# A change to a kernel

A Trainium2 kernel in Tile. Each change is traced through the code before it is run; then its result is given, and at the end why.

## The inputs

From the reference program:

~~~python
D_MODEL = 1024
BATCH = 1
SEQ = 256
DEPTH = 2
EPS = 1e-6
MIX_WIDTH = 512
N_BRANCH = 4
RET_HEADS = 4
RET_DK = MIX_WIDTH // RET_HEADS
RET_DV = MIX_WIDTH // RET_HEADS
RET_CHUNK = 128
ROPE_BASE = 10000.0
CONV_CH = MIX_WIDTH
CONV_WIDTH = 31
GMLP_CH = MIX_WIDTH
GMLP_GROUPS = 4
GMLP_GROUP_CH = GMLP_CH // GMLP_GROUPS
GMLP_CHUNK = 128
SWA_HEADS = 8
SWA_KV_HEADS = 2
SWA_GROUP = SWA_HEADS // SWA_KV_HEADS
SWA_HEAD_DIM = MIX_WIDTH // SWA_HEADS
SWA_WINDOW = 128
SWA_BLOCK = 128
REL_BUCKETS = 32
REL_MAX_DIST = 128
D_FF = ((8 * D_MODEL + 3 * 256 - 1) // (3 * 256)) * 256
RET_COLS = 4 * MIX_WIDTH
CONV_COLS = 2 * CONV_CH
GMLP_COLS = 2 * GMLP_CH
SWA_COLS = (SWA_HEADS + 2 * SWA_KV_HEADS) * SWA_HEAD_DIM
GATE_COLS = N_BRANCH * D_MODEL
IN_COLS = RET_COLS + CONV_COLS + GMLP_COLS + SWA_COLS + GATE_COLS
IN_SPLITS = [RET_COLS, RET_COLS + CONV_COLS, RET_COLS + CONV_COLS + GMLP_COLS,
             RET_COLS + CONV_COLS + GMLP_COLS + SWA_COLS]
~~~

The reference program's inputs, by name, type and shape:

~~~text
x: float32 [1, 256, 1024]
rel_bias: float32 [32, 8]
norm1_g: float32 [2, 1024]
w_in: float32 [2, 1024, 8960]
ret_gn_g: float32 [2, 512]
conv_w: float32 [2, 31, 1, 512]
conv_b: float32 [2, 512]
conv_ln_g: float32 [2, 512]
conv_ln_b: float32 [2, 512]
gmlp_ln_g: float32 [2, 512]
gmlp_ln_b: float32 [2, 512]
gmlp_ws: float32 [2, 4, 128, 128]
gmlp_bs: float32 [2, 4, 128]
swa_q_g: float32 [2, 64]
swa_k_g: float32 [2, 64]
swa_sinks: float32 [2, 8]
w_branch: float32 [2, 4, 512, 1024]
w_out: float32 [2, 1024, 1024]
norm2_g: float32 [2, 1024]
w_ffn_in: float32 [2, 1024, 5632]
w_ffn_out: float32 [2, 2816, 1024]
~~~

## The kernel

This version passes the check below. Parts that the changes do not touch are left out, as marked.

~~~python
import math
from contextlib import ExitStack
import concourse.bass as bass
import concourse.tile as tile
from concourse import mybir
from concourse._compat import with_exitstack
F32 = mybir.dt.float32
F32R = mybir.dt.float32r
AF = mybir.ActivationFunctionType
ALU = mybir.AluOpType
PSUM = bass.MemoryType.PSUM
DRAM = bass.MemoryType.DRAM
P = 128
D = 1024
T = 2
L = 2
W = 512
D_FF = 2816
TAPS = 31
EPS = 1e-6
NEG = -1e30
# ... lines 22 to 25 left out
FF_CHUNKS = (512, 512, 512, 512, 512, 256)
UNIT = 2048
C_QG, C_KG, C_CB, C_LG, C_LB, C_GB, C_SK, C_CW = 0, 1, 2, 6, 10, 14, 18, 26
NCOLS = C_CW + 4 * TAPS
K_COS, K_SIN, K_DEC, K_TRI = 0, 256, 512, 2048
NCONST = 2176
def unit_plan():
    plan = []
    def cols(mat, c0):
        plan.append((mat, 0, c0, 4, 512))
        plan.append((mat, 512, c0, 4, 512))
# ... lines 37 to 45 left out
    for n in range(2):
        cols("w_out", n * 512)
    def ff_in(j):
        for base in (0, D_FF):
            if FF_CHUNKS[j] == 512:
                cols("w_ffn_in", base + j * 512)
            else:
                plan.append(("w_ffn_in", 0, base + j * 512, 8, 256))
    def ff_out(j):
        for r in range(0, FF_CHUNKS[j], 256):
            plan.append(("w_ffn_out", j * 512 + r, 0, 2, 1024))
    ff_in(0)
    for j in range(1, len(FF_CHUNKS)):
        ff_in(j)
        ff_out(j - 1)
    ff_out(len(FF_CHUNKS) - 1)
    return plan
PLAN = unit_plan()
NU = len(PLAN)
class Kernel:
    def __init__(self, ctx, tc, a, out):
        self.tc, self.nc, self.a, self.out = tc, tc.nc, a, out
        pool = lambda name, **k: ctx.enter_context(tc.tile_pool(name=name, **k))
# ... lines 69 to 75 stand in the diff
        self.acc = pool("acc", bufs=4, space=PSUM)
        self.mid = pool("mid", bufs=4, space=PSUM)
        self.dr = pool("dr", bufs=1, space=DRAM)
        self.units = {}
        self.next_load = 0
    def load(self, i):
        nc = self.nc
        l, u = divmod(i, NU)
        _, _, _, kb, n = PLAN[u]
        raw = self.raw.tile([P, UNIT], F32, tag="raw", name="raw")
        nc.sync.dma_start(out=raw, in_=self.a["wu"][l, u])
        halves = []
        for s in range(2):
            h = self.hl.tile([P, UNIT // 2], F32R, tag="h", name="wh")
            lo = self.hl.tile([P, UNIT // 2], F32R, tag="l", name="wl")
            src = raw[:, s * 1024 : (s + 1) * 1024]
            nc.scalar.copy(h, src)
            nc.vector.tensor_tensor(out=lo, in0=src, in1=h.bitcast(F32), op=ALU.subtract)
            halves.append((h, lo))
        self.units[i] = (halves, kb, n)
    def ahead(self, upto):
        while self.next_load < min(upto, L * NU):
            with self.tc.high_priority(offset=HP):
                self.load(self.next_load)
            self.next_load += 1
    def take(self, n):
        i = self.pos
        self.pos += n
        self.ahead(self.pos + LOOK)
        return [self.units.pop(i + k) for k in range(n)]
    def mm(self, ps, act, k, unit, uk, n0, n, start, stop):
        nc = self.nc
        halves, kb, width = unit
        per = kb // 2
        h, lo = halves[uk // per]
        c = (uk % per) * width + n0
        hs, ls = h[:, c : c + n], lo[:, c : c + n]
        xh, xl = act[:, 0, k, :], act[:, 1, k, :]
        nc.tensor.matmul(ps, xh, hs, start=start, stop=False)
        nc.tensor.matmul(ps, xh, ls, start=False, stop=False)
        nc.tensor.matmul(ps, xl, hs, start=False, stop=stop)
    def cols(self, act, t, units, ps, k0=0, last=8):
        n = units[0][2]
        k = k0
        for u in units:
            for uk in range(u[1]):
                self.mm(ps[:, :n], act[t], k, u, uk, 0, n, k == 0, k == last - 1)
                k += 1
    def bank(self, pool=None, tag="mid"):
        return (pool or self.mid).tile([P, 512], F32, tag=tag, name=tag)
    def abank(self):
        return self.bank(self.acc, "acc")
# ... lines 128 to 134 stand in the diff
            self.nc.tensor.transpose(ps[:, b * P : (b + 1) * P], src[:, b * P : (b + 1) * P], self.ident)
        return ps
    def split(self, dst, k0, src, scale):
        nc = self.nc
        h, lo = dst[:, 0, k0 : k0 + 4, :], dst[:, 1, k0 : k0 + 4, :]
        s = src.rearrange("p (k m) -> p k m", k=4)
        nc.scalar.activation(h, s, AF.Copy, scale=scale)
        if scale == 1.0:
            nc.vector.tensor_tensor(out=lo, in0=s, in1=h.bitcast(F32), op=ALU.subtract)
        else:
            nc.vector.scalar_tensor_tensor(
                out=lo, in0=s, scalar=scale, in1=h.bitcast(F32), op0=ALU.mult, op1=ALU.subtract
            )
    def rsqrt(self, out, v):
        n = v.shape[1]
        self.nc.gpsimd.tensor_tensor(out=out, in0=v, in1=self.nhalf[:, :n], op=ALU.pow)
    def act_tile(self, t):
# ... lines 152 to 161 stand in the diff
            nc.scalar.activation(
                hn[n], x[:, n * 512 : (n + 1) * 512], AF.Square, scale=1.0 / 32.0, accum_out=ms[:, n : n + 1]
            )
        nc.vector.tensor_scalar(
            out=ms[:, 2:3], in0=ms[:, 0:1], scalar1=ms[:, 1:2], scalar2=EPS, op0=ALU.add, op1=ALU.add
        )
        self.rsqrt(ms[:, 3:4], ms[:, 2:3])
        for n in range(2):
            s = slice(n * 512, (n + 1) * 512)
# ... lines 171 to 181 stand in the diff
        self.x = [cp.tile([P, D], F32, name=f"x{t}") for t in range(T)]
# ... lines 183 to 192 stand in the diff
        nc, cp, a = self.nc, self.cp, self.a
        c = cp.tile([P, NCONST], F32, name="const")
        self.const = c
# ... lines 196 to 238 stand in the diff
        X = mybir.AxisListType.X
        nc.vector.tensor_reduce(out=ms[:, 0:8], in_=junk.rearrange("p (h d) -> p h d", d=64), axis=X, op=ALU.add)
        nc.vector.tensor_reduce(out=ms[:, 8:10], in_=jk.rearrange("p (h d) -> p h d", d=64), axis=X, op=ALU.add)
        nc.vector.tensor_scalar(out=ms, in0=ms, scalar1=EPS, scalar2=None, op0=ALU.add)
# ... lines 243 to 249 stand in the diff
            in1=rs[:, 0:8].rearrange("p (v j) -> p v j", v=2).unsqueeze(3).broadcast_to([P, 2, 4, 64]),
            op=ALU.mult,
        )
        nc.vector.tensor_tensor(
            out=kn.rearrange("p (v d) -> p v d", v=2),
            in0=pskv[:, 0:P].rearrange("p (v d) -> p v d", v=2),
            in1=rs[:, 8:10].unsqueeze(2).broadcast_to([P, 2, 64]),
# ... lines 257 to 262 stand in the diff
        qT = self.work("swqT")
        nc.scalar.copy(qT, pq)
        nc.vector.tensor_scalar(
            out=self.skT[:, t * P : (t + 1) * P], in0=pk[:, :P], scalar1=self.derived[:, 0:1], scalar2=None, op0=ALU.mult
        )
        self.sqT[t] = qT
    def swa_soft(self, t):
# ... lines 270 to 272 left out
        sc = self.b8.tile([P, 8, nk], F32, tag="b8", name="sc")
        mx = self.small("mx", 8)
        qT = self.sqT[t]
        for j0 in (0, 2):
            banks = [self.bank() for _ in range(2)]
# ... lines 278 to 284 left out
            for j in (j0, j0 + 1):
                for v in range(2):
                    h = 4 * v + j
                    nc.vector.tensor_tensor_reduce(
                        out=sc[:, h, :], in0=banks[v][:, (j - j0) * nk : (j - j0 + 1) * nk],
                        in1=self.bias[:, h, b0:256], scale=1.0, scalar=NEG,
                        op0=ALU.add, op1=ALU.max, accum_out=mx[:, h : h + 1],
                    )
        nm = self.small("nm", 8)
        sk = self.col[:, C_SK : C_SK + 8]
        nc.vector.tensor_tensor(out=mx, in0=mx, in1=sk, op=ALU.max)
        nc.vector.tensor_scalar(out=nm, in0=mx, scalar1=-1.0, scalar2=None, op0=ALU.mult)
        es = self.small("es", 8)
        nc.vector.tensor_tensor(out=es, in0=sk, in1=mx, op=ALU.subtract)
        nc.scalar.activation(es, es, AF.Exp)
        den = self.small("den", 8)
        for h in range(8):
            nc.scalar.activation(
                sc[:, h, :], sc[:, h, :], AF.Exp, bias=nm[:, h : h + 1], accum_out=den[:, h : h + 1]
            )
# ... lines 305 to 311 stand in the diff
            for h0 in (0, 4):
                ps = self.bank()
                for h in range(h0, h0 + 4):
                    nc.tensor.transpose(
# ... lines 316 to 321 stand in the diff
            for kb in range(t + 1):
                nc.tensor.matmul(
                    po[:, h * 64 : (h + 1) * 64], pT[:, kb, h, :], self.sv[:, kb, v * 64 : (v + 1) * 64],
                    start=(kb == 0), stop=(kb == t),
                )
        y = self.work("swy")
        nc.vector.tensor_tensor(
# ... lines 329 to 344 stand in the diff
        if k0 == 0:
            self.ca = self.cp.tile([P, 4, T * P], F32, tag="ca", name="ca")
            for c in range(4):
                nc.scalar.activation(
                    self.ca[:, c, :], self.uT[:, c, TAPS - 1 : TAPS - 1 + T * P], AF.Identity,
                    scale=w[:, c, TAPS - 1 : TAPS], bias=self.derived[:, 1 + c : 2 + c],
                )
        for k in range(k0, min(k1, TAPS - 1)):
            for c in range(4):
                nc.vector.scalar_tensor_tensor(
                    out=self.ca[:, c, :], in0=self.uT[:, c, k : k + T * P], scalar=w[:, c, k : k + 1],
                    in1=self.ca[:, c, :], op0=ALU.mult, op1=ALU.add,
                )
    def layer_stats(self, src, eps, groups=1):
        nc = self.nc
        st = self.small("bst", 6 * groups)
        mv = self.small("bmv", 2 * groups)
        n = src.shape[1] // groups
        for g in range(groups):
            nc.vector.bn_stats(out=st[:, 6 * g : 6 * g + 6], in_=src[:, g * n : (g + 1) * n])
            nc.vector.bn_aggr(out=mv[:, 2 * g : 2 * g + 2], in_=st[:, 6 * g : 6 * g + 6])
        mvv = mv.rearrange("p (g c) -> p g c", c=2)
        rs = self.small("rs", 2 * groups)
        nc.vector.tensor_scalar(out=rs[:, :groups], in0=mvv[:, :, 1], scalar1=eps, scalar2=None, op0=ALU.add)
        self.rsqrt(rs[:, groups:], rs[:, :groups])
        return mvv, rs[:, groups:]
    def normed(self, dst, src, mvv, rs, groups):
        nc = self.nc
        nb = self.small("nb", groups)
        nc.vector.scalar_tensor_tensor(
            out=nb, in0=mvv[:, :, 0], scalar=-1.0, in1=rs, op0=ALU.mult, op1=ALU.mult
        )
        n = src.shape[1] // groups
        for g in range(groups):
            nc.scalar.activation(
# ... lines 380 to 386 stand in the diff
            nc.tensor.transpose(ps[:, c * P : (c + 1) * P], self.ca[:, c, t * P : (t + 1) * P], self.ident)
# ... lines 388 to 393 stand in the diff
            s = slice(c * P, (c + 1) * P)
            nc.scalar.activation(
                z[:, s], ps2[:, s], AF.Identity,
                scale=self.col[:, C_LG + c : C_LG + c + 1], bias=self.col[:, C_LB + c : C_LB + c + 1],
# ... lines 398 to 405 stand in the diff
        r1, r2 = self.work("r1"), self.work("r2")
        v = ps.rearrange("p (h d) -> p h d", h=4)
        nc.vector.tensor_tensor(out=r1.rearrange("p (h d) -> p h d", h=4), in0=v, in1=cos, op=ALU.mult)
        r2v = r2.rearrange("p (h d) -> p h d", h=4)
        for half in range(2):
            o = half * 64
            s = sin[:, o : o + 64].unsqueeze(1).broadcast_to([P, 4, 64])
            nc.vector.tensor_tensor(
# ... lines 414 to 421 stand in the diff
        g = self.work("rg")
        nc.scalar.activation(th, ps, AF.Tanh, scale=0.5)
        nc.vector.scalar_tensor_tensor(out=g, in0=th, scalar=1.0, in1=ps, op0=ALU.add, op1=ALU.mult)
        nc.vector.tensor_tensor(out=g, in0=g, in1=self.rows[:, 0, :], op=ALU.mult)
        self.rg[t] = g
    def ret_scores(self):
        nc = self.nc
        qT, kT = self.rqk[:, 0], self.rqk[:, 1]
        self.rs = self.b8.tile([P, 4, 384], F32, tag="b8", name="rsc")
        for h in range(4):
            ps = self.bank()
            nc.tensor.matmul(ps[:, 0:256], kT[:, h, 0:P], qT[:, h, :], start=True, stop=True)
# ... lines 434 to 440 stand in the diff
            o = ps[:, h * P : (h + 1) * P]
            vs = slice(h * P, (h + 1) * P)
            if t == 0:
                nc.tensor.matmul(o, self.rs[:, h, 0:P], self.rv[0][:, vs], start=True, stop=True)
            else:
                nc.tensor.matmul(o, self.rs[:, h, P : 2 * P], self.rv[0][:, vs], start=True, stop=False)
                nc.tensor.matmul(o, self.rs[:, h, 2 * P : 3 * P], self.rv[1][:, vs], start=False, stop=True)
        mvv, rs = self.layer_stats(ps, EPS, 4)
# ... lines 449 to 455 stand in the diff
        nc.scalar.activation(s, ps, AF.Square, scale=math.sqrt(0.044715))
        nc.vector.scalar_tensor_tensor(out=s, in0=s, scalar=1.0, in1=ps, op0=ALU.add, op1=ALU.mult)
        nc.scalar.activation(s, s, AF.Tanh, scale=math.sqrt(2.0 / math.pi))
        nc.vector.scalar_tensor_tensor(out=z, in0=s, scalar=1.0, in1=ps, op0=ALU.add, op1=ALU.mult)
        return z
    def gm_v(self, t, ps):
        nc = self.nc
        v = self.gelu2(ps, "gv")
        mvv, rs = self.layer_stats(v, 4.0 * EPS)
        nc.vector.tensor_scalar(
            out=v, in0=v, scalar1=mvv[:, 0, 0:1], scalar2=rs[:, 0:1], op0=ALU.subtract, op1=ALU.mult
        )
# ... lines 468 to 474 stand in the diff
            s = slice(g * P, (g + 1) * P)
            nc.tensor.matmul(ps[:, s], self.ws[:, g, :], self.gv[t][:, s], start=True, stop=True)
        for g in range(4):
            s = slice(g * P, (g + 1) * P)
            nc.vector.scalar_tensor_tensor(
# ... lines 480 to 562 stand in the diff
            ps = self.chunk(hT)
            for t in range(T):
                th[t, n] = self.work("gth")
                self.nc.scalar.activation(th[t, n], ps[t], AF.Tanh, scale=0.5)
# ... lines 567 to 701 stand in the diff
def hybrid_trunk(ctx: ExitStack, tc: tile.TileContext, a, out):
    Kernel(ctx, tc, a, out).run()
def shape_constants():
    import numpy as np
# ... lines 706 to 720 left out
    tri = (idx[None, :] >= idx[:, None]).astype(np.float64)
    const = np.concatenate([cos2, sin2, dec.reshape(P, -1), tri], 1).astype(np.float32)
# ... lines 723 to 728 left out
    hot = ((np.arange(32)[:, None] == bucket[None, :]) & valid[None, :]).astype(np.float32)
    jmask = np.tile(np.where(valid, 0.0, NEG).astype(np.float32)[None], (8, 1))
    return const, hot, jmask, np.eye(P, dtype=np.float32)
def kernel(**inputs):
# ... lines 733 to 742 left out
        for u, (m, r0, c0, kb, n) in enumerate(PLAN):
            blk = mats[m][r0 : r0 + kb * P, c0 : c0 + n]
            wu[l, u] = blk.reshape(kb, P, n).transpose(1, 0, 2).reshape(P, UNIT)
    cols = np.empty((L, P, NCOLS), f32)
# ... lines 747 to 754 left out
    const, hot, jmask, ident = shape_constants()
# ... lines 756 to 774 left out
~~~

## The check

Each version is built for the chip and then run in the instruction-level simulator with its race detector on. The run must end, and the outputs must be finite and agree with the reference within bounds. A version can fail by a data race, a semaphore race, a deadlock, NaN or inf, wrong values, a read of memory that it has not written, or a refusal by the build. The simulator fills memory that was never written with NaN and refuses most reads of bytes that still belong to an earlier tile. Tile gives a tile its slot at its first write; tiles of one tag take their slots in the order in which the code first writes them, while other ready work may be reordered; a deadlock over slots is found when the kernel is built.

## Change 1, to the kernel above

~~~diff
--- before.py
+++ after.py
@@ -69,7 +69,7 @@
         self.cp = pool("cp", bufs=1)
         self.raw = pool("raw", bufs=2)
         self.hl = pool("hl", bufs=8)
-        self.wk = pool("wk", bufs=11)
+        self.wk = pool("wk", bufs=14)
         self.b8 = pool("b8", bufs=2)
         self.sm = pool("sm", bufs=4)
         self.yp = pool("yp", bufs=4)
@@ -128,7 +128,7 @@
     def work(self, name):
         return self.wk.tile([P, 512], F32, tag="wk", name=name)
     def small(self, name, n=10):
-        return self.sm.tile([P, n], F32, tag="s" + str(n), name=name, bufs=1 if n == P else 3)
+        return self.sm.tile([P, n], F32, tag="s" + str(n), name=name, bufs=4)
     def transpose4(self, src):
         ps = self.bank()
         for b in range(4):
@@ -152,10 +152,9 @@
         return self.cp.tile([P, 2, 8, P], F32R, tag=f"hT{t}", name=f"hT{t}")
     def y_tile(self):
         return self.yp.tile([P, 2, 4, P], F32R, tag="yT", name="yT")
-    def norm(self, t, g):
-        nc = self.nc
-        x = self.x[t]
-        hT = self.act_tile(t)
+    def norm(self, t):
+        nc = self.nc
+        x, g = self.x[t], self.ng
         ms = self.small("ms")
         hn = [self.work("hn") for _ in range(2)]
         for n in range(2):
@@ -171,11 +170,15 @@
             nc.vector.scalar_tensor_tensor(
                 out=hn[n], in0=x[:, s], scalar=ms[:, 3:4], in1=g[:, s], op0=ALU.mult, op1=ALU.mult
             )
-            self.split(hT, 4 * n, self.transpose4(hn[n]), 1.0)
-        return hT
+        def late():
+            hT = self.act_tile(t)
+            for n in range(2):
+                self.split(hT, 4 * n, self.transpose4(hn[n]), 1.0)
+            return hT
+        return late
     def load_norm(self, l, which):
         g = self.cp.tile([P, D], F32, tag="ng", name="ng")
-        self.nc.gpsimd.dma_start(out=g, in_=self.a["norms"][l, which : which + 1, :].broadcast_to([P, D]))
+        self.nc.sync.dma_start(out=g, in_=self.a["norms"][l, which : which + 1, :].broadcast_to([P, D]))
         return g
     def setup(self):
         nc, cp, a = self.nc, self.cp, self.a
@@ -183,10 +186,11 @@
         self.ident = cp.tile([P, P], F32, name="ident")
         self.nhalf = cp.tile([P, 10], F32, name="nhalf")
         nc.gpsimd.memset(self.nhalf, -0.5)
-        nc.scalar.dma_start(out=self.x[0], in_=a["x"][0:P])
+        nc.sync.dma_start(out=self.x[0], in_=a["x"][0:P])
+        nc.scalar.dma_start(out=self.ident, in_=a["ident"])
         self.ng = self.load_norm(0, 0)
-        nc.scalar.dma_start(out=self.ident, in_=a["ident"])
-        nc.scalar.dma_start(out=self.x[1], in_=a["x"][P : 2 * P])
+        self.ahead(1)
+        nc.sync.dma_start(out=self.x[1], in_=a["x"][P : 2 * P])
         self.uT = cp.tile([P, 4, TAPS - 1 + T * P], F32, name="uT")
         nc.gpsimd.memset(self.uT[:, :, : TAPS - 1], 0.0)
     def constants(self):
@@ -196,43 +200,44 @@
         rel = cp.tile([32, 8], F32, name="rel")
         hot = self.wk.tile([32, 384], F32, tag="wk", name="hot")
         jm = self.wk.tile([8, 384], F32, tag="wk", name="jm")
-        nc.gpsimd.dma_start(out=rel, in_=a["rel_bias"])
-        nc.gpsimd.dma_start(out=hot, in_=a["hot"])
-        nc.gpsimd.dma_start(out=jm, in_=a["jmask"])
+        nc.sync.dma_start(out=rel, in_=a["rel_bias"])
+        nc.sync.dma_start(out=hot, in_=a["hot"])
+        nc.sync.dma_start(out=jm, in_=a["jmask"])
         ps = self.bank()
         nc.tensor.matmul(ps[:8, :384], rel, hot, start=True, stop=True)
         r8 = self.wk.tile([8, 384], F32, tag="wk", name="r8")
         nc.vector.tensor_tensor(out=r8, in0=ps[:8, :384], in1=jm, op=ALU.add)
         rd = self.dr.tile([8, P, 384], F32, name="rd")
-        nc.gpsimd.dma_start(out=rd, in_=r8.unsqueeze(1).broadcast_to([8, P, 384]))
+        nc.sync.dma_start(out=rd, in_=r8.unsqueeze(1).broadcast_to([8, P, 384]))
         self.bias = cp.tile([P, 8, 256], F32, name="bias")
         skew = bass.AP(rd.tensor, rd.offset + 127, ap=[[383, P], [P * 384, 8], [1, 256]])
-        nc.gpsimd.dma_start(out=self.bias, in_=skew)
-        nc.gpsimd.dma_start(out=c, in_=a["const"])
+        nc.sync.dma_start(out=self.bias, in_=skew)
+        nc.sync.dma_start(out=c, in_=a["const"])
     def layer_constants(self, l):
         nc, cp, a = self.nc, self.cp, self.a
         self.col = cp.tile([P, NCOLS], F32, tag="col", name="col")
-        nc.gpsimd.dma_start(out=self.col, in_=a["cols"][l])
+        nc.sync.dma_start(out=self.col, in_=a["cols"][l])
         self.derived = cp.tile([P, 5], F32, tag="derived", name="derived")
-        nc.vector.scalar_tensor_tensor(
-            out=self.derived[:, 0:1], in0=self.col[:, C_QG : C_QG + 1], scalar=0.125,
-            in1=self.col[:, C_KG : C_KG + 1], op0=ALU.mult, op1=ALU.mult,
+        qk = self.derived[:, 0:1]
+        nc.gpsimd.tensor_scalar(
+            out=qk, in0=self.col[:, C_QG : C_QG + 1], scalar1=0.125, scalar2=None, op0=ALU.mult
         )
-        nc.vector.tensor_scalar(
+        nc.gpsimd.tensor_tensor(out=qk, in0=qk, in1=self.col[:, C_KG : C_KG + 1], op=ALU.mult)
+        nc.gpsimd.tensor_scalar(
             out=self.derived[:, 1:5], in0=self.col[:, C_CB : C_CB + 4], scalar1=2.0, scalar2=None, op0=ALU.mult
         )
     def layer_rows(self, l):
         nc, cp, a = self.nc, self.cp, self.a
         self.rows = cp.tile([P, 3, W], F32, tag="rows", name="rows")
-        nc.gpsimd.dma_start(out=self.rows, in_=a["rows"][l : l + 1].broadcast_to([P, 3, W]))
+        nc.sync.dma_start(out=self.rows, in_=a["rows"][l : l + 1].broadcast_to([P, 3, W]))
         self.ws = cp.tile([P, 4, P], F32, tag="ws", name="ws")
-        nc.gpsimd.dma_start(out=self.ws, in_=a["wsT"][l])
+        nc.sync.dma_start(out=self.ws, in_=a["wsT"][l])
         tri = self.const[:, K_TRI : K_TRI + P].unsqueeze(1).broadcast_to([P, 4, P])
-        nc.vector.tensor_tensor(out=self.ws, in0=self.ws, in1=tri, op=ALU.mult)
+        nc.gpsimd.tensor_tensor(out=self.ws, in0=self.ws, in1=tri, op=ALU.mult)
     def swa_qk(self, t, psq, pskv):
         nc = self.nc
         junk = self.work("swsq")
-        jk = self.small("swsqk", 128)
+        jk = self.sm.tile([P, P], F32, tag="jk", name="jk", bufs=1)
         ms = self.small("swms")
         nc.scalar.activation(junk, psq, AF.Square, scale=0.125)
         nc.scalar.activation(jk, pskv[:, 0:P], AF.Square, scale=0.125)
@@ -243,7 +248,7 @@
         rs = self.small("swrs")
         self.rsqrt(rs, ms)
         qn = self.work("swqn")
-        kn = self.small("swkn", 128)
+        kn = self.sm.tile([P, P], F32, tag="kn", name="kn", bufs=2)
         nc.vector.tensor_tensor(
             out=qn.rearrange("p (j v d) -> p v j d", j=4, v=2),
             in0=psq.rearrange("p (v j d) -> p v j d", v=2, j=4),
@@ -257,6 +262,9 @@
             op=ALU.mult,
         )
         nc.scalar.copy(self.sv[:, t, :], pskv[:, P : 2 * P])
+        return qn, kn
+    def swa_qkT(self, t, qn, kn):
+        nc = self.nc
         pq = self.transpose4(qn)
         pk = self.bank()
         nc.tensor.transpose(pk[:, :P], kn, self.ident)
@@ -305,7 +313,7 @@
         nc.vector.tensor_tensor(out=den, in0=den, in1=es, op=ALU.add)
         nc.vector.reciprocal(den, den)
         return sc, den
-    def swa_out(self, t, sc, den, dst):
+    def swa_pT(self, t, sc):
         nc = self.nc
         pT = self.b8.tile([P, t + 1, 8, P], F32, tag="b8", name="pT")
         for kb in range(t + 1):
@@ -316,6 +324,9 @@
                         ps[:, (h - h0) * P : (h - h0 + 1) * P], sc[:, h, kb * P : (kb + 1) * P], self.ident
                     )
                 nc.scalar.copy(pT[:, kb, h0 : h0 + 4, :], ps.rearrange("p (h m) -> p h m", h=4))
+        return pT
+    def swa_pv(self, t, pT, den):
+        nc = self.nc
         po = self.bank()
         for h in range(8):
             v = h // 4
@@ -329,16 +340,18 @@
             out=y.rearrange("p (h d) -> p h d", h=8), in0=po.rearrange("p (h d) -> p h d", h=8),
             in1=den.unsqueeze(2).broadcast_to([P, 8, 64]), op=ALU.mult,
         )
-        self.split(dst, 0, self.transpose4(y), 1.0)
-    def conv_in(self, t, psa, psg):
+        return y
+    def conv_gate(self, psa, psg):
         nc = self.nc
         th = self.work("cvth")
         nc.scalar.activation(th, psg, AF.Tanh, scale=0.5)
         u = self.work("cvu")
         nc.vector.scalar_tensor_tensor(out=u, in0=th, scalar=1.0, in1=psa, op0=ALU.add, op1=ALU.mult)
+        return u
+    def conv_uT(self, t, u):
         ps = self.transpose4(u)
         o = TAPS - 1 + t * P
-        nc.scalar.copy(self.uT[:, :, o : o + P], ps.rearrange("p (c m) -> p c m", c=4))
+        self.nc.scalar.copy(self.uT[:, :, o : o + P], ps.rearrange("p (c m) -> p c m", c=4))
     def conv_taps(self, k0, k1):
         nc = self.nc
         w = self.col[:, C_CW : C_CW + 4 * TAPS].rearrange("p (c k) -> p c k", c=4)
@@ -380,7 +393,7 @@
                 dst[:, g * n : (g + 1) * n], src[:, g * n : (g + 1) * n], AF.Identity,
                 scale=rs[:, g : g + 1], bias=nb[:, g : g + 1],
             )
-    def conv_out(self, t, dst):
+    def conv_norm(self, t):
         nc = self.nc
         ps = self.bank()
         for c in range(4):
@@ -388,6 +401,9 @@
         mvv, rs = self.layer_stats(ps, 4.0 * EPS)
         cn = self.work("cvn")
         self.normed(cn, ps, mvv, rs, 1)
+        return cn
+    def conv_act(self, t, cn):
+        nc = self.nc
         ps2 = self.transpose4(cn)
         z, th = self.work("cvz"), self.work("cvt")
         for c in range(4):
@@ -398,8 +414,8 @@
             )
         nc.scalar.activation(th, z, AF.Tanh, scale=0.5)
         nc.vector.scalar_tensor_tensor(out=z, in0=th, scalar=1.0, in1=z, op0=ALU.add, op1=ALU.mult)
-        self.split(dst, 0, z, 0.5)
-    def rotary(self, t, ps, dst):
+        self.emit_y(1, t, z, 0.5)
+    def rotary(self, t, ps):
         nc = self.nc
         cos = self.const[:, K_COS + t * P : K_COS + (t + 1) * P].unsqueeze(1).broadcast_to([P, 4, P])
         sin = self.const[:, K_SIN + t * P : K_SIN + (t + 1) * P]
@@ -414,8 +430,7 @@
                 out=r2v[:, :, o : o + 64], in0=v[:, :, 64 - o : 128 - o], in1=s, op=ALU.mult
             )
         nc.vector.tensor_tensor(out=r1, in0=r1, in1=r2, op=ALU.add)
-        pt = self.transpose4(r1)
-        nc.scalar.copy(dst[:, :, t * P : (t + 1) * P], pt.rearrange("p (h m) -> p h m", h=4))
+        return r1
     def ret_gate(self, t, ps):
         nc = self.nc
         th = self.work("rth")
@@ -434,7 +449,7 @@
             nc.tensor.matmul(ps[:, 256:384], kT[:, h, P : 2 * P], qT[:, h, P : 2 * P], start=True, stop=True)
             d = self.const[:, K_DEC + 384 * h : K_DEC + 384 * (h + 1)]
             nc.vector.tensor_tensor(out=self.rs[:, h, :], in0=ps[:, :384], in1=d, op=ALU.mult)
-    def ret_out(self, t, dst):
+    def ret_out(self, t):
         nc = self.nc
         ps = self.bank()
         for h in range(4):
@@ -449,7 +464,7 @@
         y = self.work("ry")
         self.normed(y, ps, mvv, rs, 4)
         nc.vector.tensor_tensor(out=y, in0=y, in1=self.rg[t], op=ALU.mult)
-        self.split(dst, 0, self.transpose4(y), 0.5)
+        return y
     def gelu2(self, ps, name):
         nc = self.nc
         s, z = self.work(name + "s"), self.work(name)
@@ -468,7 +483,7 @@
         nc.vector.tensor_tensor(out=v, in0=v, in1=self.rows[:, 1, :], op=ALU.mult)
         nc.vector.tensor_tensor(out=v, in0=v, in1=self.rows[:, 2, :], op=ALU.add)
         self.gv[t] = v
-    def gm_out(self, t, u, dst):
+    def gm_out(self, t, u):
         nc = self.nc
         ps = self.bank()
         for g in range(4):
@@ -480,83 +495,124 @@
                 out=u[:, s], in0=ps[:, s], scalar=self.col[:, C_GB + g : C_GB + g + 1], in1=u[:, s],
                 op0=ALU.add, op1=ALU.mult,
             )
-        self.split(dst, 0, self.transpose4(u), 0.5)
     def chunk(self, act, pool=None):
         units = self.take(2)
         ps = [self.abank() for _ in range(T)]
         for i, u in enumerate(units):
             for t in range(T):
                 self.cols(act, t, [u], ps[t], 4 * i)
+            self.tick()
         return ps
-    def mixers(self, l, hT):
-        nc = self.nc
-        Y = {}
-        self.layer_constants(l)
+    def spawn(self, gen):
+        if next(gen, DONE) is not DONE:
+            self.tasks.append(gen)
+        return gen
+    def tick(self):
+        self.tasks = [g for g in self.tasks if next(g, DONE) is not DONE]
+    def finish(self, gen):
+        for _ in gen:
+            pass
+    def swa_task(self, t, psq, pskv):
+        qk = self.swa_qk(t, psq, pskv)
+        yield
+        self.swa_qkT(t, *qk)
+        yield
+        yield
+        sc, den = self.swa_soft(t)
+        yield
+        yield
+        pT = self.swa_pT(t, sc)
+        yield
+        y = self.swa_pv(t, pT, den)
+        yield
+        self.emit_y(3, t, self.transpose4(y), 1.0)
+    def emit_y(self, b, t, src, scale):
+        self.Y[b, t] = self.y_tile()
+        self.split(self.Y[b, t], 0, src, scale)
+    def conv_task(self, pa, pg):
+        us = [self.conv_gate(pa[t], pg[t]) for t in range(T)]
+        yield
+        for t in range(T):
+            self.conv_uT(t, us[t])
+        yield
+        k = 0
+        per = TAP_PLAN
+        for n in per:
+            self.conv_taps(k, k + n)
+            k += n
+            yield
+        cn = [self.conv_norm(t) for t in range(T)]
+        yield
+        for t in range(T):
+            self.conv_act(t, cn[t])
+    def rot_task(self, ps, i):
+        rs = [self.rotary(t, ps[t]) for t in range(T)]
+        yield
+        for t in range(T):
+            pt = self.transpose4(rs[t])
+            self.nc.scalar.copy(self.rqk[:, i, :, t * P : (t + 1) * P], pt.rearrange("p (h m) -> p h m", h=4))
+    def ret_task(self, pg):
+        for t in range(T):
+            self.ret_gate(t, pg[t])
+        yield
+        self.ret_scores()
+        yield
+        ys = [self.ret_out(t) for t in range(T)]
+        yield
+        for t in range(T):
+            self.emit_y(0, t, self.transpose4(ys[t]), 0.5)
+    def gm_task(self, pu):
+        us = [self.gelu2(pu[t], "gu") for t in range(T)]
+        yield
+        for t in range(T):
+            self.gm_out(t, us[t])
+        yield
+        for t in range(T):
+            self.emit_y(2, t, self.transpose4(us[t]), 0.5)
+    def columns(self, l, h0, h1_late):
+        nc = self.nc
+        self.Y, tasks = {}, {}
         uq = self.take(2)
         ukv = self.take(1)
         self.sv = self.cp.tile([P, T, P], F32, tag="sv", name="sv")
         self.skT = self.cp.tile([P, T * P], F32, tag="skT", name="skT")
         self.sqT = {}
+        hT = [h0]
         for t in range(T):
             psq, pskv = self.abank(), self.abank()
             self.cols(hT, t, uq, psq)
+            if t == 0:
+                hT.append(h1_late())
             self.cols(hT, t, ukv, pskv)
-            self.swa_qk(t, psq, pskv)
+            tasks[3, t] = self.spawn(self.swa_task(t, psq, pskv))
+            if l == 0 and t == 0:
+                self.layer_constants(0)
         if l == 0:
             self.constants()
-        self.layer_rows(l)
-        Y[3] = [self.y_tile() for _ in range(T)]
         pa = self.chunk(hT)
-        s0 = self.swa_soft(0)
+        if l == 0:
+            self.layer_rows(0)
         pg = self.chunk(hT)
-        for t in range(T):
-            self.conv_in(t, pa[t], pg[t])
-        self.swa_out(0, *s0, Y[3][0])
-        s1 = self.swa_soft(1)
+        tasks[1] = self.spawn(self.conv_task(pa, pg))
+        pq = self.chunk(hT)
         self.rqk = self.b8.tile([P, 2, 4, T * P], F32, tag="b8", name="rqk")
-        pq = self.chunk(hT)
-        for t in range(T):
-            self.rotary(t, pq[t], self.rqk[:, 0])
-        self.swa_out(1, *s1, Y[3][1])
+        tq = self.spawn(self.rot_task(pq, 0))
         pk = self.chunk(hT)
-        for t in range(T):
-            self.rotary(t, pk[t], self.rqk[:, 1])
-        self.conv_taps(0, 4)
+        tk = self.spawn(self.rot_task(pk, 1))
         pv = self.chunk(hT)
         self.rv, self.rg, self.gv = {}, {}, {}
         for t in range(T):
             self.rv[t] = self.work("rv")
             nc.scalar.copy(self.rv[t], pv[t])
-        self.ret_scores()
         pg = self.chunk(hT)
-        for t in range(T):
-            self.ret_gate(t, pg[t])
-        Y[0] = [self.y_tile() for _ in range(T)]
-        for t in range(T):
-            self.ret_out(t, Y[0][t])
-        self.conv_taps(4, 8)
+        tasks[0] = self.spawn(self.ret_task(pg))
         pv = self.chunk(hT)
         for t in range(T):
             self.gm_v(t, pv[t])
-        self.conv_taps(8, 14)
         pu = self.chunk(hT)
-        gu = [self.gelu2(pu[t], "gu") for t in range(T)]
-        self.conv_taps(14, 18)
-        yield Y
-        Y[2] = [self.y_tile() for _ in range(T)]
-        for t in range(T):
-            self.gm_out(t, gu[t], Y[2][t])
-        self.conv_taps(18, 22)
-        yield
-        self.conv_taps(22, 26)
-        yield
-        self.conv_taps(26, 30)
-        yield
-        Y[1] = [self.y_tile() for _ in range(T)]
-        for t in range(T):
-            self.conv_out(t, Y[1][t])
-        while True:
-            yield
+        tasks[2] = self.spawn(self.gm_task(pu))
+        need = {3: [tasks[3, 0], tasks[3, 1]], 0: [tasks[0]], 2: [tasks[2]], 1: [tasks[1]]}
+        return hT, need
     def gates(self, hT):
         th = {}
         for n in range(2):
@@ -567,135 +623,173 @@
         return th
     def branch_evac(self, i, t, n, ps, th):
         nc = self.nc
-        m = self.mix[t][:, n * 512 : (n + 1) * 512]
+        m = self.mix[:, t, n * 512 : (n + 1) * 512]
         if i == 0:
             nc.vector.scalar_tensor_tensor(out=m, in0=th, scalar=1.0, in1=ps, op0=ALU.add, op1=ALU.mult)
         else:
             nc.vector.scalar_tensor_tensor(out=th, in0=th, scalar=1.0, in1=ps, op0=ALU.add, op1=ALU.mult)
             nc.vector.tensor_tensor(out=m, in0=m, in1=th, op=ALU.add)
-    def branch(self, i, Y, th):
+    def branch(self, i, b, th):
         units = self.take(2)
         last = i == 3
         order = [(t, n) for t in range(T) for n in range(2)] if last else [(t, n) for n in range(2) for t in range(T)]
-        for t, n in order:
+        for s, (t, n) in enumerate(order):
             ps = self.abank()
             for k in range(4):
-                self.mm(ps, Y[t], k, units[n], k, 0, 512, k == 0, k == 3)
+                self.mm(ps, self.Y[b, t], k, units[n], k, 0, 512, k == 0, k == 3)
             self.branch_evac(i, t, n, ps, th[t, n])
-    def ffn(self, hT):
-        nc = self.nc
-        accs = {}
-        acts = {}
-        def evac(j, t, pg, pu):
+            if s % 2 == 1:
+                self.tick()
+            if last and s == 2:
+                self.mixT(0)
+    def mixT(self, t):
+        m = self.act_tile(t)
+        for n in range(2):
+            self.split(m, 4 * n, self.transpose4(self.mix[:, t, n * 512 : (n + 1) * 512]), 0.5)
+        self.mT[t] = m
+    def residual(self, t, n, ps):
+        xs = self.x[t][:, n * 512 : (n + 1) * 512]
+        self.nc.vector.tensor_tensor(out=xs, in0=xs, in1=ps, op=ALU.add)
+    def project(self):
+        units = [self.take(2) for _ in range(2)]
+        late = []
+        for t in range(T):
+            for n in range(2):
+                ps = self.abank()
+                self.cols(self.mT, t, units[n], ps)
+                if t == 0 and n == 0:
+                    self.mixT(1)
+                self.residual(t, n, ps)
+                if t == 1 and n == 0:
+                    h0 = late[0]()
+            late.append(self.norm(t))
+        return h0, late[1]
+    def ffn(self, l, h0, h1_late):
+        nc = self.nc
+        accs, acts = {}, {}
+        last = len(FF_CHUNKS) - 1
+        hT = [h0, None]
+        def gate(j, pg):
             n = FF_CHUNKS[j]
             th = self.work("fth")
             nc.scalar.activation(th[:, :n], pg[:, :n], AF.Tanh, scale=0.5)
             nc.vector.scalar_tensor_tensor(
                 out=th[:, :n], in0=th[:, :n], scalar=1.0, in1=pg[:, :n], op0=ALU.add, op1=ALU.mult
             )
+            return th
+        def up(j, th, pu):
+            n = FF_CHUNKS[j]
             nc.vector.tensor_tensor(out=th[:, :n], in0=th[:, :n], in1=pu[:, :n], op=ALU.mult)
-            return th
-        def to_act(j, t, s):
+        def to_act(j, s):
             kb = FF_CHUNKS[j] // P
-            y = self.y_tile()
-            ps = self.bank()
-            for b in range(kb):
-                nc.tensor.transpose(ps[:, b * P : (b + 1) * P], s[:, b * P : (b + 1) * P], self.ident)
-            h, lo = y[:, 0, :kb, :], y[:, 1, :kb, :]
-            src = ps[:, : kb * P].rearrange("p (k m) -> p k m", k=kb)
-            nc.scalar.activation(h, src, AF.Copy, scale=0.5)
-            nc.vector.scalar_tensor_tensor(
-                out=lo, in0=src, scalar=0.5, in1=h.bitcast(F32), op0=ALU.mult, op1=ALU.subtract
-            )
-            return y
-        def ff_in(j):
+            acts[j] = []
+            for t in range(T):
+                y = self.y_tile()
+                ps = self.bank()
+                for b in range(kb):
+                    nc.tensor.transpose(ps[:, b * P : (b + 1) * P], s[t][:, b * P : (b + 1) * P], self.ident)
+                h, lo = y[:, 0, :kb, :], y[:, 1, :kb, :]
+                src = ps[:, : kb * P].rearrange("p (k m) -> p k m", k=kb)
+                nc.scalar.activation(h, src, AF.Copy, scale=0.5)
+                nc.vector.scalar_tensor_tensor(
+                    out=lo, in0=src, scalar=0.5, in1=h.bitcast(F32), op0=ALU.mult, op1=ALU.subtract
+                )
+                acts[j].append(y)
+        def out_mm(j, units, ts):
+            for i, u in enumerate(units):
+                for t in ts:
+                    for n in range(2):
+                        if (t, n) not in accs:
+                            accs[t, n] = self.abank()
+                        for uk in range(2):
+                            self.mm(
+                                accs[t, n], acts[j][t], 2 * i + uk, u, uk, n * 512, 512,
+                                j == 0 and i == 0 and uk == 0,
+                                j == last and i == len(units) - 1 and uk == 1,
+                            )
+        prev = None
+        for j in range(last + 1):
             kb = 2 if FF_CHUNKS[j] == 512 else 1
             pg = [self.bank() for _ in range(T)]
-            pu = [self.bank() for _ in range(T)]
+            s = [None] * T
             if j == 0:
                 ug, uu = self.take(kb), self.take(kb)
+                pu = [None] * T
                 for t in range(T):
                     self.cols(hT, t, ug, pg[t])
+                    s[t] = gate(j, pg[t])
+                    if t == 0:
+                        hT[1] = h1_late()
+                    pu[t] = self.bank()
                     self.cols(hT, t, uu, pu[t])
+                    up(j, s[t], pu[t])
             else:
-                for ps in (pg, pu):
-                    k = 0
-                    for u in self.take(kb):
-                        for t in range(T):
-                            self.cols(hT, t, [u], ps[t], k)
-                        k += u[1]
-            ss = [evac(j, t, pg[t], pu[t]) for t in range(T)]
-            return lambda: [to_act(j, t, ss[t]) for t in range(T)]
-        last = len(FF_CHUNKS) - 1
-        def ff_out(js, order):
-            units = {j: self.take(FF_CHUNKS[j] // 256) for j in js}
-            for ts in order:
-                for j in js:
-                    for i, u in enumerate(units[j]):
-                        for t in ts:
-                            for n in range(2):
-                                if (t, n) not in accs:
-                                    accs[t, n] = self.abank()
-                                for uk in range(2):
-                                    self.mm(
-                                        accs[t, n], acts[j][t], 2 * i + uk, u, uk, n * 512, 512,
-                                        j == 0 and i == 0 and uk == 0,
-                                        j == last and i == len(units[j]) - 1 and uk == 1,
-                                    )
-                if last in js:
-                    for t in ts:
-                        yield t, [accs[t, n] for n in range(2)]
-        pend = ff_in(0)
-        for j in range(1, last + 1):
-            nxt = ff_in(j)
-            acts[j - 1] = pend()
-            pend = nxt
-            if j < last:
-                list(ff_out([j - 1], [(0, 1)]))
-        acts[last] = pend()
-        yield from ff_out([last - 1, last], [(0,), (1,)])
+                k = 0
+                for i, u in enumerate(self.take(kb)):
+                    for t in range(T):
+                        self.cols(hT, t, [u], pg[t], k)
+                    k += u[1]
+                    if i == 0:
+                        to_act(j - 1, prev)
+                s = [gate(j, pg[t]) for t in range(T)]
+                pu = [self.bank() for _ in range(T)]
+                k = 0
+                for u in self.take(kb):
+                    for t in range(T):
+                        self.cols(hT, t, [u], pu[t], k)
+                    k += u[1]
+                for t in range(T):
+                    up(j, s[t], pu[t])
+                if j < last:
+                    out_mm(j - 1, self.take(FF_CHUNKS[j - 1] // 256), (0, 1))
+            prev = s
+            if j == 2 and l + 1 < L:
+                self.ng = self.load_norm(l + 1, 0)
+                self.layer_constants(l + 1)
+                self.layer_rows(l + 1)
+        ua, ub = self.take(FF_CHUNKS[last - 1] // 256), self.take(FF_CHUNKS[last] // 256)
+        out_mm(last - 1, ua, (0,))
+        to_act(last, prev)
+        out_mm(last, ub, (0,))
+        late = []
+        def close(t):
+            for n in range(2):
+                self.residual(t, n, accs[t, n])
+                if l == L - 1:
+                    nc.sync.dma_start(
+                        out=self.out[t * P : (t + 1) * P, n * 512 : (n + 1) * 512],
+                        in_=self.x[t][:, n * 512 : (n + 1) * 512],
+                    )
+            if l + 1 < L:
+                late.append(self.norm(t))
+        close(0)
+        out_mm(last - 1, ua, (1,))
+        h0 = late[0]() if late else None
+        out_mm(last, ub, (1,))
+        close(1)
+        return h0, late[1] if late else None
     def run(self):
-        nc = self.nc
         self.pos = 0
+        self.tasks = []
+        self.mT = {}
         self.setup()
         self.ahead(LOOK)
-        hT = [self.norm(t, self.ng) for t in range(T)]
+        h0 = self.norm(0)()
+        h1 = self.norm(1)
         for l in range(L):
-            mx = self.mixers(l, hT)
-            Y = next(mx)
-            self.mix = [self.cp.tile([P, D], F32, tag=f"mix{t}", name=f"mix{t}") for t in range(T)]
+            hT, need = self.columns(l, h0, h1)
             self.ng = self.load_norm(l, 1)
             for i, b in enumerate(BRANCHES):
                 th = self.gates(hT)
-                next(mx)
-                self.branch(i, Y[b], th)
-            mT = []
-            for t in range(T):
-                m = self.act_tile(t)
-                for n in range(2):
-                    self.split(m, 4 * n, self.transpose4(self.mix[t][:, n * 512 : (n + 1) * 512]), 0.5)
-                mT.append(m)
-            units = [self.take(2) for _ in range(2)]
-            hT = []
-            for t in range(T):
-                for n in range(2):
-                    ps = self.abank()
-                    self.cols(mT, t, units[n], ps)
-                    xs = self.x[t][:, n * 512 : (n + 1) * 512]
-                    nc.vector.tensor_tensor(out=xs, in0=xs, in1=ps, op=ALU.add)
-                hT.append(self.norm(t, self.ng))
-            h2 = hT
-            if l + 1 < L:
-                self.ng = self.load_norm(l + 1, 0)
-            hT = []
-            for t, accs in self.ffn(h2):
-                for n in range(2):
-                    xs = self.x[t][:, n * 512 : (n + 1) * 512]
-                    nc.vector.tensor_tensor(out=xs, in0=xs, in1=accs[n], op=ALU.add)
-                    if l == L - 1:
-                        nc.sync.dma_start(out=self.out[t * P : (t + 1) * P, n * 512 : (n + 1) * 512], in_=xs)
-                if l + 1 < L:
-                    hT.append(self.norm(t, self.ng))
+                for g in need[b]:
+                    self.finish(g)
+                if i == 0:
+                    self.mix = self.b8.tile([P, T, D], F32, tag="b8", name="mix")
+                self.branch(i, b, th)
+            h0, h1 = self.project()
+            h0, h1 = self.ffn(l, h0, h1)
+DONE = object()
+TAP_PLAN = (1,) * 20 + (2,) * 5
 LOOK = 4
 HP = 0
 @with_exitstack
~~~

### Trace

1. Hunks in order.
- Pools: `wk` 11 to 14; small tags all get `bufs=4`.
- `norm` returns a closure `late` that holds `hn[0..1]` and allocates tag `hT{t}` when called.
- Setup, constants, rows and norms DMAs go to `nc.sync`; `derived` and the `ws` mask move to GpSimd.
- `jk` (1 buffer) and `kn` (2) replace tag `s128`.
- `swa_*`, `conv_*`, `rotary`, `ret_out` and `gm_out` are cut into stages, driven by generators through `spawn`, `tick` and `finish`.
- `mix` moves from `cp` to tag `b8`.
- `branch`, `mixT`, `project`, `ffn` and `run` are reordered.

2. Space, in bytes per partition, small tiles rounded to 32. `cp`: x 8192, ident 512, nhalf 64, uT 4576, const 8704, rel 32, bias 8192, col 608, derived 32, rows 6144, ws 2048, sv 1024, skT 1024, ca 4096, hT 16384, ng 4096, giving 65728. raw 16384, hl 65536 (two tags of 8×4096), wk 28672, b8 16384, yp 16384. Small tags s1, s2, s4, s6, s8, s10, s24 take 320×4=1280; jk 512; kn 1024. The total is 211904. The Trainium skill's SBUF page gives about 208 KiB usable, 212992. The old total is 65728+8192+16384+65536+22528+16384+16384+960+512=212608. The new version is 704 smaller, so it fits.

3. Tick schedule. Both `swa_task`s are spawned before `pa`. Ticks 1-2 fall in pa (`swa_qkT`, idle), 3-4 in pg (`swa_soft`, idle), 5-6 in pq (`swa_pT`, `swa_pv`), 7-8 in pk (emit Y3), 9-10 in rv's chunk, 11-12 in ret's pg, 13-14 in gm's pv, 15-16 in pu. Each `gates` gives four ticks and each `branch` two.

4. Does tag `b8` with two slots deadlock? Tick 3 writes sc0 and then sc1, so both slots are full. Tick 5: pT0's first copy needs a slot. sc0 is freed after its 8 transposes, which fill two `mid` banks and need no copy. pT0 then takes that slot. pT1 comes next: sc1 has 16 transposes in 2×2=4 banks. `mid` has 4, and the two banks of pT0 are freed by its copies. All four groups can therefore land before any copy to pT1; sc1 is freed and pT1 starts. It is exactly enough. The conv_uT and `po` banks come later in tag order, and no older `mid` tile is held: the qkT banks, soft banks and h1_late banks have readers that need no b8 slot.

5. Rest of b8. rqk's first write is at tick 7, after both pv stages of tick 6 were issued; pT0 frees a slot. `rsc` is written at tick 13. `mix` is written in branch 0, after ret_scores and ret_out (13, 14) release rqk and rsc. Its size is 2×1024×4=8192, equal to sc. It ends at `mixT(1)` in `project`, before layer 1's sc0.

6. Small tag `s8`, four slots: mx0, nm0, es0, den0, and den0 lives to tick 6. mx1, nm1 and es1 take the three freed slots. den1 needs one more: mx1 is free once nm1 and `out=es, in0=sk, in1=mx` have read it, neither of which needs den1. This closes. Between ticks 3 and 6 no other s8 tile appears; ret_out's mv and rs come at 14. `jk` has one slot and its reader is the reduce just after it. kn has two, for t=0,1.

7. `yp`, four slots: Y3 (tick 7), Y0 (tick 15), Y2 (tick 18), Y1 (tick 32). Y2 is issued during the first `gates`, before branch 0 frees a pair. Meanwhile it holds two `mid` banks; the gate chunks use `acc`, the evacuations use wk and mix, and no other `mid` tile is needed before tick 31. So the first branch's matmuls can run. The value of BRANCHES is left out; `need` is written in the order 3, 0, 2, 1. FFN: at the end acts[4] and acts[5] make four tiles.

8. Conv tap count: `(1,) * 20 + (2,) * 5` gives 30 = TAPS-1. First trip `conv_taps(0, 1)`: allocates ca, initialises it with tap 30, adds tap 0. Middle, the 21st: (20,22). Last: (28,30), at tick 30. conv_norm is at 31 and conv_act at 32. If branch order differed, `finish(g)` would exhaust the generator; stale entries yield DONE on the next tick.

9. `wk` live sets. Around gm_v there are rv, rg and ry pairs plus s and z: about 8-10 tiles. gates 2 with conv_act has four th, two cn, and z/th pairs, at most 10. Is `hn` held by a closure a cycle? norm(1) keeps 2 while columns writes none before `h1_late()`; in `project` at most 4. Each fits 14.

10. `acc`, four banks: pa and pg fill them; conv_gate runs at spawn, before pq. In the FFN four accs persist, and pg/pu use `mid`: pg0, pg1, two to_act banks, pu0, pu1. `gate` needs only pg, so pu follows without a cycle. In j=0, pg[1]'s slot comes only at its first write.

11. Moved names. `late` calls `act_tile(t)`: in `project`, `late[0]()` comes after both `cols(mT,0,...)`; h1 is built in ffn after all mT[1] reads. `mixT(0)` at s==2 follows (0,0),(0,1), so mix[:,0] is final, and the last gate reads of hT0 are already issued. `mixT(1)` comes before `cols(mT,1)`. In `columns`, hT[1] is appended before t=1.

12. Constants. `layer_constants(0)` precedes tick 1, where swa_qkT reads derived. `constants()` precedes soft's bias read and `layer_rows(0)`'s K_TRI read. Layer 1's col, rows and ws are reloaded at j==2, after all mixer reads of layer 0. ng(l+1,0) is also loaded there; both norms of `project` already consumed the old ng, and the closure reads only hn.

13. Engine legality and DMA. The new GpSimd operands are SBUF F32 only; derived's in-place pair stays on the same partitions, and tile dependencies order it. Sync DMAs here do no cast or accumulate, as HWDGE requires. The rd write has 8×128 runs, far below 65,535 per engine. The DMA page says a queue does not order rd's write before the skew read. Moving both to SP removes no wait: the read names `rd.tensor`, the same tile tensor, and the dependency carries a completion semaphore whichever engine issues.

14. Weight order. Takes run 2, 1, eight chunks of 2, then gates 4 plus branch 2 four times, then 4, then the FFN. Per j there are gate units, up units, then out(j-1) only when `j < last`; finally ua=2, ub=1. For j=5, kb=1, k runs 0..7 and stops at 7. `out_mm` starts at j=0,i=0,uk=0 and stops at j=5,i=0,uk=1 for each t. This matches PLAN.

15. Weighing: no fault was found. The riskiest new access is pT1's first write while sc0, sc1 and pT0 share two slots; it closes by `self.mid = pool("mid", bufs=4, space=PSUM)`, exactly the four transpose banks sc1 needs. Next are den1's slot and the margin of about 1,000 bytes. The forecast is that the version passes, with a slot deadlock the main residual risk.

Verdict before the run: it passes the check (chance of passing: 86 in 100).

### Result

The version passed the check.

## Why change 1 passed

A near version deadlocked:

~~~text
DeadlockException: Deadlock detected!
Tile swsqk_338 (needed by I-341, InstActivation from kernel.py::243) is waiting for a slot of tag 's128' of pool 'sm' (bufs=1); all of that tag's slots are held by swkn_277.
Tile acc_483 (needed by I-485, InstMatmult from kernel.py::114) is waiting for a slot of tag 'acc' (without tag= or offset=, a tile's tag is its name) of pool 'acc' (bufs=4); all of that tag's slots are held by acc_287, acc_288, acc_388, acc_389.
Tile ng_3303 (needed by I-3304, InstDMACopy from kernel.py::181) is waiting for a slot of tag 'ng' (without tag= or offset=, a tile's tag is its name) of pool 'cp' (bufs=1); all of that tag's slots are held by ng_1380.
[cut]
~~~

From that version to this one:

~~~diff
--- before.py
+++ after.py
@@ -129,5 +129,5 @@
         return self.wk.tile([P, 512], F32, tag="wk", name=name)
     def small(self, name, n=10):
-        return self.sm.tile([P, n], F32, tag="s" + str(n), name=name, bufs=1 if n == P else 3)
+        return self.sm.tile([P, n], F32, tag="s" + str(n), name=name, bufs=4)
     def transpose4(self, src):
         ps = self.bank()
@@ -238,5 +238,5 @@
         nc = self.nc
         junk = self.work("swsq")
-        jk = self.small("swsqk", 128)
+        jk = self.sm.tile([P, P], F32, tag="jk", name="jk", bufs=1)
         ms = self.small("swms")
         nc.scalar.activation(junk, psq, AF.Square, scale=0.125)
@@ -249,5 +249,5 @@
         self.rsqrt(rs, ms)
         qn = self.work("swqn")
-        kn = self.small("swkn", 128)
+        kn = self.sm.tile([P, P], F32, tag="kn", name="kn", bufs=2)
         nc.vector.tensor_tensor(
             out=qn.rearrange("p (j v d) -> p v j d", j=4, v=2),
~~~

The fault in the message is gone because `jk` and `kn` no longer share a slot. In the near version both came from `small(..., 128)`, tag `s128`, `bufs=1`. The message shows `swsqk_338` waiting while `swkn_277` holds that slot.

kn of t=0 is freed only after `nc.tensor.transpose(pk[:, :P], kn, self.ident)` in `swa_qkT`, now a stage later than `swa_qk(1, ...)`.

The message names only the slot; the rest of the cycle is likely this. The jk of t=1 feeds `ms`, then `rs`, then `qn`. In `constants()`, `hot` shares tag `wk` and must be first written after that `qn`. The matmul on `hot` is the first write of a `mid` bank that precedes `pk` in tag order. So `pk`, and with it the transpose that frees kn of t=0, waits for jk of t=1. The section on the check gives the deciding rule: tiles of one tag are first written in code order. The waits on `acc` and `ng` are likely consequences.

Here `tag="jk", bufs=1` makes jk wait only for the reduce issued just after it, and `tag="kn", bufs=2` holds both kn tiles. The diff also raises the other small tags from 3 slots to 4, which the printed part of the message does not name. It is likely needed too: with three `s8` slots, es1 would wait while mx1, nm1 and den0 hold them, and den0 is freed only in `swa_pv`, whose `po` bank follows the transposes of sc1. The kernel before the change kept one shared slot safely because `swa_qk(0)` issued its transpose before `swa_qk(1)` began, and before `constants()`.

On a chip. No chip run of this version is shown, and a pass in the simulator leaves that open.

The trace in hindsight. The right outcome rests on mostly sound counts. Step 6 touches the real place, "`jk` has one slot and its reader is the reduce just after it. kn has two", but never follows kn across the yield through `wk` order, `constants()` and the `mid` order.

Step 1 is false in "Setup, constants, rows and norms DMAs go to `nc.sync`": the `ident` load is still `nc.scalar.dma_start`. Step 4 is false where it says that the soft banks have readers that need no b8 slot: those readers write `sc[:, h, :]`, a `b8` tile. It does no harm, because sc0 and sc1 get their slots before pT0 asks for one. The byte sums recount to 211904 and 212608, with about 1,000 bytes spare; ticks 5 to 32 and the 30 taps also recount.

Step 14's "This matches PLAN" rests partly on left-out mixer entries, and step 7's branch order on the unseen `BRANCHES`. The pass settles the slot doubts over `b8`, `s8`, `yp`, `wk` and `acc` for this build. It does not show that four `mid` banks are the least that work; fewer were not run.

To carry over. When a function is split so that a tile's last read moves to a later stage, list every tile of the same tag first written in between. Follow first-write order through the other tags too, including setup code called between the stages.
